# A change to a kernel

A Trainium2 kernel in Tile. Each change is traced through the code before it is run; then its result is given, and at the end why.

## The inputs

From the reference program:

~~~python
D_MODEL = 1024
BATCH = 1
SEQ = 256
DEPTH = 2
N_A_LAYERS = DEPTH // 2
N_B_LAYERS = DEPTH - N_A_LAYERS
D_FF = 256 * ((8 * D_MODEL // 3 + 255) // 256)
CONV_WIDTH = 3
HEAD_DIM = 64
N_HEADS = D_MODEL // (2 * HEAD_DIM)
Q_BLOCK = 128
EPS = 1e-6
LAMBDA_STD = 0.1
DEPTH_2 = 1
A_HEADS = 4
A_DK = 128
A_DV = 128
A_CHUNK = 64
A_QK_W = A_HEADS * A_DK
A_V_W = A_HEADS * A_DV
B_HEADS = 8
B_KV_GROUPS = 2
B_HPG = B_HEADS // B_KV_GROUPS
B_HEAD_DIM = 64
B_Q_W = B_HEADS * B_HEAD_DIM
B_KV_W = B_KV_GROUPS * B_HEAD_DIM
CMP_LEN = 32
CMP_STRIDE = 16
CMP_HIDDEN = 256
SEL_LEN = 64
SEL_TOPK = 16
WINDOW = 512
FORCE_SCORE = 1e4
NEG = -1e30
ROPE_THETA = 500000.0
ROT_DIM = B_HEAD_DIM // 4
D_FF_2 = 4 * D_MODEL
IN_SIZES = [A_QK_W, A_QK_W, A_V_W, A_V_W,
            B_Q_W, 6 * B_KV_W, 3 * B_HEADS,
            2 * D_MODEL]
N_IN = int(sum(IN_SIZES))
SPLIT_POINTS = [int(v) for v in np.cumsum(IN_SIZES)[:-1]]
_drawn_inputs = setup_inputs
def setup_inputs(seed=0):
    out = dict(first_inputs(seed))
    for name, value in second_inputs(seed + 1).items():
        if name != "x":
            out[name + "_2"] = value
    return out
def setup_inputs(seed=0):
    import zlib
    import numpy as np
    out = dict(_drawn_inputs(seed))
    spreads = {}
    factors = {'g_kv': 3.3,
     'g_subln': 4.71,
     'norm1_g_2': 7.3,
     'lb_param_2': 4.169,
     'hgrn_norm_g_2': 8.0,
     'cmp_pe_k_2': 23.133,
     'cmp_pe_v_2': 50.597,
     'cmp_w1_k_2': 3.743,
     'cmp_w2_k_2': 3.594,
     'norm2_g_2': 16.845,
     'final_g_2': 7.725}
    for name, (base, spread) in spreads.items():
        noise = np.random.default_rng([zlib.crc32(name.encode()), seed]).standard_normal(out[name].shape)
        drawn = base * np.exp(spread * noise) if base else spread * noise
        out[name] = __import__('jax').numpy.asarray(drawn.astype(out[name].dtype))
    for name, factor in factors.items():
        out[name] = (out[name] * factor).astype(out[name].dtype)
    return out
~~~

## The kernel

This version passes the check below. Parts that the changes do not touch are left out, as marked.

~~~python
import math
from contextlib import ExitStack, contextmanager
import numpy as np
import concourse.bass as bass
import concourse.tile as tile
from concourse import mybir
from concourse._compat import with_exitstack
F32 = mybir.dt.float32
F32R = mybir.dt.float32r
BF16 = mybir.dt.bfloat16
I32 = mybir.dt.int32
U8 = mybir.dt.uint8
AF = mybir.ActivationFunctionType
OP = mybir.AluOpType
AX = mybir.AxisListType
P = 128
T = 256
D = 1024
KD = D // P
FT = 22
FT2 = 32
LAG = 8
HB = 13
EPS = 1e-6
NEG = -1e30
LAMBDA_INIT = 0.8 - 0.6 * math.exp(-0.3)
MAGIC = 1.5 * 2.0 ** 23
PI_F = 3.1415925
GELU_C = math.sqrt(2.0 / math.pi)
C_ID, C_NEG, C_TRI, C_UP, C_IND, C_CADD, C_CBIN, C_FREQ, C_HH = 0, 128, 256, 384, 512, 514, 546, 578, 586
C_WC, C_SUB, C_NG, C_PE, C_W2K, C_W2V, C_LAM, C_N = 598, 622, 624, 752, 784, 1040, 1168, 1424
def _two_pi_parts():
    rest, parts = 2.0 * math.pi, []
    for _ in range(3):
        e = 2.0 ** (math.floor(math.log2(rest)) - 7)
        parts.append(math.floor(rest / e) * e)
        rest -= parts[-1]
    return parts + [rest]
TWO_PI_PARTS = _two_pi_parts()
# ... lines 40 to 44 left out
    same = i[:, None] // 64 == i[None, :] // 64
# ... lines 46 to 48 left out
    for tb in range(2):
# ... lines 50 to 58 left out
    def add(n, w=1024, src="w", side=False):
        for _ in range(n // 2):
            chunks.append((src, pos[src], w, side))
            pos[src] += 1
    def ffn(nf, per, nq=2):
        add(4 * nq, side=True)
        add(LAG * per - 4 * nq)
        for f in range(LAG, nf, 2):
            add(2 * per)
            add(2)
        add(LAG)
    ffn(FT, 2, 1)
    add(8, side=True)
# ... lines 72 to 80 left out
    add(4, w=792, src="kv")
    add(4)
    add(4, w=792, src="kv")
# ... lines 84 to 91 left out
    def __init__(self, c, h, l):
        self.c, self.h, self.l = c, h, l
class Stream:
    RAW = 3
    SLOTS = 10
# ... lines 97 to 101 left out
        self.chunks, _ = _plan()
# ... lines 103 to 110 left out
    def load(self, fine=0):
        while self.loaded < (fine or self.n) and self.loaded < self.RAW + self.n_lo // 2:
            c = self.loaded
            src, i, w, _ = self.chunks[c]
            t = self.raw_pool.tile([P, 2, 1024], F32, name=f"raw{c}", tag="raw")
            ap = self.srcs[src][i]
            if fine:
                for k in range(2):
                    self.nc.sync.dma_start(t[:, k, :w], ap[:, k])
            else:
                self.nc.sync.dma_start(t[:, :, :w], ap)
            self.raw[c] = t
            self.loaded += 1
    def views(self, i, part):
        c, s = divmod(i, 2)
        _, _, w, side = self.chunks[c]
        r, d = self.raw[c], self.parts[i][part]
        if not side:
            return r[:, s, :w], d[:, :w]
        return (r[:, :, s * 512:s * 512 + 512].rearrange("p s (k c) -> p s k c", k=4),
                d.rearrange("p (k s c) -> p s k c", k=4, s=2))
    def hi(self):
        i = self.n_hi
        if i >= 2 * self.n or (i >= self.SLOTS and i - self.SLOTS not in self.free):
            return False
        self.load()
        if i // 2 not in self.raw:
            return False
        self.parts[i] = tuple(self.hl_pool.tile([P, 1024], F32R, name=f"{t}{i}", tag=t) for t in ("wh", "wl"))
        r, h = self.views(i, 0)
        self.nc.scalar.activation(h, r, AF.Copy)
        self.n_hi += 1
        return True
    def lo(self):
        i = self.n_lo
        if i >= self.n_hi:
            return False
        r, h = self.views(i, 0)
        _, l = self.views(i, 1)
        self.nc.vector.tensor_tensor(l, r, h.bitcast(F32), op=OP.subtract)
        self.n_lo += 1
        self.load()
        return True
    def pump(self, n=1):
        for _ in range(n):
            self.hi()
            self.lo()
    def take(self, n=1):
        out = []
        for c in range(self.taken, self.taken + n):
            while self.n_lo < 2 * c + 2:
                k = self.n_lo
                self.pump()
                assert self.n_lo > k, c
            (h0, l0), (h1, l1) = self.parts[2 * c], self.parts[2 * c + 1]
            out.append(Chunk(c, (h0, h1), (l0, l1)))
        self.taken += n
        return out
    def done(self, ch, s=None):
        for k in (0, 1) if s is None else (s,):
            self.free.add(2 * ch.c + k)
@with_exitstack
def tile_model(ctx: ExitStack, tc: tile.TileContext, w, wkv, x_in, gains, cst_in, pos_in, lbp, out):
    nc = tc.nc
    pool = ctx.enter_context(tc.tile_pool(name="sb", bufs=1))
    raw_pool = ctx.enter_context(tc.tile_pool(name="raw", bufs=Stream.RAW))
    hl_pool = ctx.enter_context(tc.tile_pool(name="hl", bufs=Stream.SLOTS))
    psum = ctx.enter_context(tc.tile_pool(name="ps", bufs=2, space=bass.MemoryType.PSUM))
    uid = [0]
    def sb(shape, tag, dt=F32, bufs=1):
        uid[0] += 1
        return pool.tile(shape, dt, name=f"{tag}_{uid[0]}", tag=tag, bufs=bufs)
    def ps(tag, n=512):
        uid[0] += 1
        return psum.tile([P, n], F32, name=f"{tag}_{uid[0]}", tag=tag)
    def bcast(src, off, n):
        return bass.AP(tensor=src.tensor, offset=src.offset + off, ap=[[0, P], [1, n]])
    st = Stream(nc, raw_pool, hl_pool, {"w": w, "kv": wkv})
    g0 = sb([1, D], "gain", bufs=2)
    nc.gpsimd.dma_start(g0, gains[0:1, :])
    x = sb([P, 2, D], "x")
    nc.sync.dma_start(x[:, 0], x_in[0:P, :])
    cst = sb([P, C_LAM], "cst")
    nc.scalar.dma_start(cst[:, :P], cst_in[:, :P])
    ident = cst[:, C_ID:C_ID + P]
    ones = sb([1, P], "ct")
    nc.vector.memset(ones, 1.0)
# ... lines 198 to 202 left out
    def gain_load(i):
        g = sb([P, D], "gain", bufs=2)
        nc.sync.dma_start(g, bcast(gains, i * D, D))
        return g
    def rsqrt(ss, n, tag):
        k = ss.shape[-1]
        v = sb([P, k], tag + "v", bufs=2)
        r = sb([P, k], tag + "r", bufs=2)
        nc.vector.tensor_scalar(v, ss, 1.0 / n, EPS, op0=OP.mult, op1=OP.add)
        nc.gpsimd.tensor_tensor(r, v, half[:, :k], op=OP.pow)
        return r
    class Bound:
        def __init__(self, gpost, mul, gpre, kind="xt"):
            self.ids = (gpost, gpre)
            self.mul = mul
            self.kind = kind
            self.g = [None, None]
            self.xn = {}
            self.ss = {}
            self.v = {}
            self.t = {}
            self.r = {}
            self.xt = None
        def pre(self, n):
            return self.g[1][:, n * 512:(n + 1) * 512]
        def prep(self):
            for i in range(2):
                self.prep1(i)
        def prep1(self, i):
            if self.ids[i] is not None and self.g[i] is None:
                self.g[i] = gain_load(self.ids[i])
        def square(self, src, n, key):
            if n == 0:
                self.ss[key] = sb([P, 2], "ss", bufs=2)
            junk = sb([P, 512], "junk", BF16)
            nc.scalar.activation(junk, src, AF.Square, accum_out=self.ss[key][:, n:n + 1])
        def root(self, key, n):
            ss = self.ss[key]
            if n == 0:
                self.v[key] = sb([P, 2], "ssv", bufs=2)
                nc.vector.tensor_scalar(self.v[key][:, 0:1], ss[:, 0:1], 1.0 / D, EPS, op0=OP.mult, op1=OP.add)
                return
            v = self.v[key]
            nc.vector.scalar_tensor_tensor(v[:, 1:2], ss[:, 1:2], 1.0 / D, v[:, 0:1], op0=OP.mult, op1=OP.add)
            self.r[key] = sb([P, 1], "ssr", bufs=2)
            nc.gpsimd.tensor_tensor(self.r[key], v[:, 1:2], half[:, :1], op=OP.pow)
# ... lines 249 to 261 left out
        def c2(self, tb):
            if self.ids[0] is None:
                return
            r = self.r[tb]
            for n in range(2):
                c = slice(n * 512, (n + 1) * 512)
                nc.vector.scalar_tensor_tensor(x[:, tb, c], self.t[tb][:, c], r, x[:, tb, c], op0=OP.mult, op1=OP.add)
                self.square(x[:, tb, c], n, tb)
        def c0(self, tb):
            ss = sb([P, 2], "ss", bufs=2)
            v = sb([P, 2], "ssv", bufs=2)
            junk = sb([P, D], "junk", BF16)
            nc.scalar.activation(junk, x[:, tb], AF.Square, accum_out=ss[:, 0:1])
            nc.vector.tensor_scalar(v[:, 0:1], ss[:, 0:1], 1.0 / D, EPS, op0=OP.mult, op1=OP.add)
            self.r[tb] = sb([P, 1], "ssr", bufs=2)
            nc.gpsimd.tensor_tensor(self.r[tb], v[:, 0:1], half[:, :1], op=OP.pow)
        def gain(self, tb, n):
            c = slice(n * 512, (n + 1) * 512)
            nc.vector.tensor_tensor(self.xn[tb][:, c], x[:, tb, c], self.pre(n), op=OP.mult)
        def scale(self, tb, n):
            c = slice(n * 512, (n + 1) * 512)
            nc.vector.tensor_scalar(self.xn[tb][:, c], self.xn[tb][:, c], self.r[tb], None, op0=OP.mult)
        def c3a(self, tb):
            self.xn[tb] = sb([P, D], "tmp", bufs=2)
            for n in range(2):
                self.gain(tb, n)
                if self.ids[0] is not None:
                    self.root(tb, n)
        def c3b(self, tb):
            self.scale(tb, 0)
            self.scale(tb, 1)
        def c3(self, tb):
            self.c3a(tb)
            self.c3b(tb)
        def fill(self, tb):
            if self.kind is None:
                return
            if tb == 0:
                self.xt = XT(self.kind)
            self.xt.fill(tb, self.xn[tb])
    class XT:
        def __init__(self, kind):
            if kind == "xt":
                self.h = sb([P, KD, T], "xth", F32R)
                self.l = sb([P, KD, T], "xtl", F32R)
                self.tiles = None
            else:
                self.tiles = [(htile(), htile()) for _ in range(KD // 2)]
        def H(self, k, tb=None):
            v = self.h[:, k] if self.tiles is None else self.tiles[k // 2][0][:, k % 2]
            return v if tb is None else v[:, tb * P:(tb + 1) * P]
        def L(self, k, tb=None):
            v = self.l[:, k] if self.tiles is None else self.tiles[k // 2][1][:, k % 2]
            return v if tb is None else v[:, tb * P:(tb + 1) * P]
        def fill(self, tb, xn):
            cs = slice(tb * P, (tb + 1) * P)
            for hf in range(2):
                pt = ps("tr")
                for j in range(4):
                    k = hf * 4 + j
                    nc.tensor.transpose(pt[:, j * P:(j + 1) * P], xn[:, k * P:(k + 1) * P], ident)
                if self.tiles is None:
                    ks = slice(hf * 4, hf * 4 + 4)
                    v = pt.rearrange("p (k t) -> p k t", k=4)
                    nc.scalar.activation(self.h[:, ks, cs], v, AF.Copy)
                    nc.vector.tensor_tensor(self.l[:, ks, cs], v, self.h[:, ks, cs].bitcast(F32), op=OP.subtract)
                else:
                    for j in range(2):
                        h, l = (t[:, :, cs] for t in self.tiles[hf * 2 + j])
                        v = pt[:, j * 2 * P:(j + 1) * 2 * P].rearrange("p (k t) -> p k t", k=2)
                        nc.scalar.activation(h, v, AF.Copy)
                        nc.vector.tensor_tensor(l, v, h.bitcast(F32), op=OP.subtract)
    def mm(o, a, b, start, stop):
        nc.tensor.matmul(o, lhsT=a, rhs=b, start=start, stop=stop)
    def ws_piece(o, ch, s, xt, ks=range(KD)):
        ks = list(ks)
        wh, wl = ch.h[s], ch.l[s]
        for i, k in enumerate(ks):
            c = slice(k * P, (k + 1) * P)
            mm(o, wh[:, c], xt.H(k), i == 0, False)
            mm(o, wh[:, c], xt.L(k), False, False)
            mm(o, wl[:, c], xt.H(k), False, i == len(ks) - 1)
    def xs_mm(o, ah, al, bh, bl, start, stop):
        mm(o, ah, bh, start, False)
        mm(o, al, bh, False, False)
        mm(o, ah, bl, False, stop)
    def row(acc, tb, n, h, ch, s, start, stop):
        t = slice(tb * P, (tb + 1) * P)
        c = slice(n * 512, (n + 1) * 512)
        xs_mm(acc(tb, n), h[0][:, t], h[1][:, t], ch.h[s][:, c], ch.l[s][:, c], start, stop)
    def new_acc():
        t = [ps("acc", D).rearrange("p (t c) -> p t c", t=2) for _ in range(2)]
        return lambda tb, n: t[n][:, tb]
    last = {}
    def split(dst, src):
        last["act"] = nc.scalar.activation(dst[:, 0], src, AF.Copy).ins
        last["dve"] = nc.vector.tensor_tensor(dst[:, 1], src, dst[:, 0].bitcast(F32), op=OP.subtract).ins
    class Order:
        def __init__(self):
            self.at = 0
            self.prev = {}
        def mark(self, keep):
            traced = nc.cur_bb.bb.instructions
            for i in traced[self.at:]:
                if i.engine not in (nc.tensor.engine, nc.scalar.engine, nc.vector.engine, nc.gpsimd.engine):
                    continue
                if keep and i.engine in self.prev:
                    tc.add_manual_dep(
                        i, self.prev[i.engine],
                        mybir.DependencyInfo(mybir.DependencyClass.NoSync, mybir.DependencyReason.DATA),
                        reason="ordered")
                self.prev[i.engine] = i.name
            self.at = len(traced)
    order = Order()
    @contextmanager
    def ordered():
        order.mark(False)
        yield
        order.mark(True)
    def later(f):
        with tc.issue_after(last["act"]), tc.issue_after(last["dve"]):
            f()
    def htile():
        return sb([P, 2, T], "h", F32R, bufs=HB)
    def stage_ab(bd, evac, nq=2):
        xt = bd.xt
        chunks = st.take(2 * nq)
        with ordered():
            for tb in range(2):
                for q in range(nq):
                    o = ps("mm")
# ... lines 393 to 408 left out
    def silu_tok(stg):
        def f(q, tb, o):
            v = o.rearrange("p (f s t) -> p f s t", f=2, s=2)
            h = sb([P, 2, P], "h", F32, bufs=HB)
            ev = sb([P, D], "ev", bufs=2)
            s_ = ev[:, :T].rearrange("p (f t) -> p f t", f=2)
            nc.scalar.activation(s_, v[:, :, 0], AF.Silu)
            nc.vector.tensor_tensor(h, s_, v[:, :, 1], op=OP.mult)
            stg[q, tb] = h
        return f
    def relu_tok(stg):
        def f(q, tb, o):
            h = sb([P, 4, P], "h", F32, bufs=HB)
            ev = sb([P, D], "ev", bufs=2)
            nc.scalar.activation(ev[:, :512], o, AF.Relu)
            nc.vector.scalar_tensor_tensor(h.rearrange("p f t -> p (f t)"), o, 0.0, ev[:, :512], op0=OP.max, op1=OP.mult)
            stg[q, tb] = h
        return f
    def copy_tok(stg):
        def f(q, tb, o):
            h = sb([P, 4, P], "h", F32, bufs=HB)
            nc.scalar.activation(h.rearrange("p f t -> p (f t)"), o, AF.Copy)
            stg[q, tb] = h
        return f
    def ab_T(stg, per_q, f0, n=2):
        o = ps("tr").rearrange("p (s t) -> p s t", s=2)
        for i in range(n):
            q, j = divmod(f0 + i, per_q)
            for tb in range(2):
                nc.tensor.transpose(o[:, i, tb * P:(tb + 1) * P], stg[q, tb][:, j], ident)
        return o
    def ffn_evac(o):
        ev = sb([P, 4, T], "ev", bufs=2)
        s, hf = ev[:, 0], ev[:, 1]
        nc.scalar.activation(s, o[:, 0], AF.Silu)
        nc.vector.tensor_tensor(hf, s, o[:, 1], op=OP.mult)
        h = htile()
        split(h, hf)
        return h[:, 0], h[:, 1]
    def relu_evac(o):
        o = o[:, 0]
        ev = sb([P, 4, T], "ev", bufs=2)
        s, hf = ev[:, 0], ev[:, 1]
        nc.scalar.activation(s, o, AF.Relu)
        nc.vector.scalar_tensor_tensor(hf, o, 0.0, s, op0=OP.max, op1=OP.mult)
        h = htile()
        split(h, hf)
        return h[:, 0], h[:, 1]
    class Tail:
        def __init__(self, hs, chunks, acc, first, bd):
            self.hs, self.chunks, self.acc, self.first, self.bd = hs, chunks, acc, first, bd
            self.n = len(hs)
        def row(self, tb, i):
            last = i == self.n - 1
            for n in range(2):
                row(self.acc, tb, n, self.hs[i], self.chunks[i // 2], i % 2, self.first and i == 0, last)
                if last:
                    self.bd.c1(tb, self.acc(tb, n), n)
            if tb:
                st.done(self.chunks[i // 2], i % 2)
        def lead(self):
            with ordered():
                for i in range(self.n - 1):
                    self.row(0, i)
                    st.pump()
        def close(self, at=None, ahead=0):
            bd, n = self.bd, self.n
            at = n - 1 if at is None else at
            with ordered():
                for i in range(at, n):
                    self.row(0, i)
                rows = list(range(ahead, n - 1))
                for i in rows[:2]:
                    self.row(1, i)
                st.hi()
                bd.c2(0)
                bd.c3a(0)
                st.hi()
                st.lo()
                bd.c3b(0)
                for i in rows[2:4]:
                    self.row(1, i)
                    st.hi()
                    st.lo()
                for i in rows[4:]:
                    self.row(1, i)
                    st.hi()
                st.lo()
                bd.fill(0)
                self.row(1, n - 1)
                st.hi()
                st.lo()
                bd.c2(1)
                bd.c3a(1)
                st.lo()
                bd.c3b(1)
                while st.lo():
                    pass
    def tail(hs, chunks, acc, first, bd):
        t = Tail(hs, chunks, acc, first, bd)
        t.lead()
        t.close()
    def ffn(bd, nf, per, out_bd, hooks, nq=2):
        stg = {}
        stage_ab(bd, (silu_tok if per == 2 else relu_tok)(stg), nq)
        xt = bd.xt
        evac = ffn_evac if per == 2 else relu_evac
        acc = new_acc()
        na = 4 * nq // per
        pq = 4 // per
        hs = [None] * nf
        late = list(range(0, na, 2))
        def ab_pair(f0):
            o = ab_T(stg, pq, f0)
            for i in range(2):
                h = htile()
                split(h, o[:, i])
                hs[f0 + i] = (h[:, 0], h[:, 1])
        pend = []
        for f in range(na, nf):
            with ordered():
                o = ps("mm").rearrange("p (s t) -> p s t", s=2)
                for g in range(per):
# ... lines 532 to 534 left out
                    ch, s = pend.pop(0)
                    ws_piece(o[:, g], ch, s, xt)
                    st.pump()
                    st.done(ch, s)
# ... lines 539 to 556 left out
        tail(hs[nf - LAG:], st.take(LAG // 2), acc, False, out_bd)
    def conv(bd, out_bd):
        stg = {}
        stage_ab(bd, copy_tok(stg))
        xt = bd.xt
        got = {}
        def get(p):
            n = q = p // 2
            if q not in got:
                if n < 4:
                    got[n] = ab_T(stg, 4, 2 * n)
                else:
                    o = got[n] = ps("mm").rearrange("p (s t) -> p s t", s=2)
# ... lines 570 to 574 left out
                    if n == 4:
                        nc.scalar.activation(u2, o[:, 0], AF.Copy)
            return u2 if p == 8 else got[q][:, p % 2]
        u2 = sb([P, T], "u2")
        zs = [None] * KD
# ... lines 580 to 597 left out
        acc = new_acc()
        tail(zs, st.take(4), acc, True, out_bd)
    def section(o, xt, tb, chunks, n, at=None):
        for k in range(KD):
            if at and k in at:
                at[k]()
            ch = chunks[k // 4]
            c = slice((k % 2) * n, (k % 2 + 1) * n)
            s = (k // 2) % 2
            xs_mm(o[:, :n], xt.H(k, tb), xt.L(k, tb), ch.h[s][:, c], ch.l[s][:, c], k == 0, k == KD - 1)
    def finish(chunks, n=2):
        for ch in chunks:
            st.done(ch)
            st.pump(n)
    b0 = Bound(None, 1.0, None)
    st.load(1)
    nc.sync.dma_start(x[:, 1], x_in[P:, :])
    st.load()
    g0b = [ps("acc", D)[:, :512] for _ in range(2)]
    for n in range(2):
        mm(g0b[n], ones, g0[:, n * 512:(n + 1) * 512], True, True)
    b0.pre = lambda n: g0b[n]
    with ordered():
        b0.c0(0)
        b0.c3(0)
        st.pump(1)
        st.pump(1)
        b0.c0(1)
        b0.fill(0)
        b0.c3(1)
        st.pump(2)
    def small_constants():
# ... lines 630 to 638 left out
        nc.vector.tensor_tensor(lam_p, lam_v[:, :, 0], lam_v[:, :, 1], op=OP.mult)
        nc.vector.tensor_reduce(lam_s, lam_p, axis=AX.X, op=OP.add)
        lam_e = sb([P, 2], "lame")
        nc.scalar.activation(lam_e, lam_s, AF.Exp)
        nc.vector.tensor_tensor(neglam, lam_e[:, 1:2], lam_e[:, 0:1], op=OP.subtract)
        nc.vector.tensor_scalar(neglam, neglam, -LAMBDA_INIT, None, op0=OP.add)
# ... lines 645 to 649 left out
        for tb in range(2):
# ... lines 651 to 667 left out
    negm = cst[:, C_NEG:C_NEG + P]
# ... lines 669 to 677 left out
    def kv_gain():
        kvb.prep1(1)
    def kv_pre():
        with ordered():
            for tb in range(2):
                kvb.c0(tb)
                kvb.c3(tb)
    def kv_fill():
        for tb in range(2):
            kvb.fill(tb)
# ... lines 688 to 691 left out
    def v_part(s, tb):
        if tb == 0:
            vch[s] = st.take(2)
        o = ps("mm")
        section(o, kvt, tb, vch[s], 512)
        nc.scalar.activation(v[:, tb, s * 512:(s + 1) * 512], o, AF.Copy)
        if tb:
            finish(vch[s])
# ... lines 700 to 705 left out
    def att_kq(h):
        ch = st.take()[0]
        o = ps("mm").rearrange("p (s t) -> p s t", s=2)
        ws_piece(o[:, 0], ch, 0, kvt)
        st.pump(1)
        ws_piece(o[:, 1], ch, 1, qx)
        st.done(ch)
        kq = sb([P, 2, T], "opair", bufs=2)
        nc.scalar.activation(kq[:, 0], o[:, 0], AF.Copy)
        nc.scalar.activation(kq[:, 1], o[:, 1], AF.Copy, scale=0.125)
        st.pump(1)
        return kq
    def att_scores(h, kq):
        sc = ps("acc", D).rearrange("p (c k) -> p c k", c=2)
        for c in range(2):
            r = slice(c * 64, c * 64 + 64)
            mm(sc[:, c, 0:256], kq[r, 1, P:], kq[r, 0], True, True)
            mm(sc[:, c, 256:384], kq[r, 1, :P], kq[r, 0, :P], True, True)
        return sc
    def att_soft(h, sc):
        ev = sb([P, D], "ev", bufs=2)
        dg = sc[:, :, 128:384].rearrange("p c (a k) -> p c a k", a=2)
        nc.vector.tensor_tensor(dg, dg, negm[:, None, None, :].to_broadcast([P, 2, 2, P]), op=OP.add)
        nm = sb([P, 4], "nm", bufs=2)
        p = ev[:, :768].rearrange("p (c k) -> p c k", c=2)
        sm = sb([P, 4], "sm", bufs=2)
        spans = (slice(0, 256), slice(256, 384))
        for i, sp in enumerate(spans):
            nc.vector.tensor_reduce(nm[:, 2 * i:2 * i + 2], sc[:, :, sp], axis=AX.X, op=OP.max, negate=True)
        for i, sp in enumerate(spans):
            for c in range(2):
                q = 2 * i + c
                nc.scalar.activation(p[:, c, sp], sc[:, c, sp], AF.Exp, bias=nm[:, q:q + 1], accum_out=sm[:, q:q + 1])
        r = sb([P, 4], "smr", bufs=2)
        nc.vector.reciprocal(r, sm)
        rl = sb([P, 4], "rl", bufs=2)
        nc.vector.tensor_scalar(rl, r, neglam, None, op0=OP.mult)
        at = sb([P, D], "tmp", bufs=2)
        for i, sp in enumerate(spans):
            nc.vector.tensor_scalar(p[:, 1, sp], p[:, 1, sp], rl[:, 2 * i + 1:2 * i + 2], None, op0=OP.mult)
            nc.vector.scalar_tensor_tensor(at[:, sp], p[:, 0, sp], r[:, 2 * i:2 * i + 1], p[:, 1, sp],
                                           op0=OP.mult, op1=OP.add)
        return at
    def att_T(h):
        pt = ps("tr")
        a = aa[h]
        for j in range(3):
            nc.tensor.transpose(pt[:, j * P:(j + 1) * P], a[:, j * P:(j + 1) * P], ident)
        nc.scalar.activation(a[:, 384:768], pt[:, :384], AF.Copy)
    def att_av(h):
        aT = aa[h][:, 384:768]
        o = ps("tr")
        hc = slice(h * P, (h + 1) * P)
        mm(o[:, 0:P], aT[:, 256:], v[:, 0, hc], True, True)
        mm(o[:, P:2 * P], aT[:, 0:P], v[:, 0, hc], True, False)
        mm(o[:, P:2 * P], aT[:, P:2 * P], v[:, 1, hc], False, True)
        i = h % 2 * 2
        ss = sb([P, 2], "oss", bufs=2)
        junk = sb([P, T], "junk", BF16)
        for b in range(2):
            c = slice(b * P, (b + 1) * P)
            nc.scalar.activation(junk[:, c], o[:, c], AF.Square, accum_out=ss[:, b:b + 1])
        r = rsqrt(ss, P, "ro")
        nc.vector.tensor_tensor(opairs[h // 2][:, i:i + 2], o[:, :T].rearrange("p (a b) -> p a b", a=2),
                                r[:, :, None].to_broadcast([P, 2, P]), op=OP.mult)
    oxb = {}
    def att_out(pr):
        hh, ll = htile(), htile()
        oxb[pr] = (hh, ll)
        op = opairs[pr]
        pt = ps("tr")
        for j in range(4):
            nc.tensor.transpose(pt[:, j * P:(j + 1) * P], op[:, j], ident)
        vv = pt.rearrange("p (h t) -> p h t", h=2)
        nc.scalar.activation(hh, vv, AF.Copy, scale=gsub_s)
        nc.vector.scalar_tensor_tensor(ll, vv, gsub_s, hh.bitcast(F32), op0=OP.mult, op1=OP.subtract)
    b5 = Bound(9, 1.0, 10)
    aa = {}
    for h in range(8):
        if h in (5, 6):
            v_part(1, h - 5)
        kq = att_kq(h)
        if h == 7:
            att_out(0)
            att_out(1)
            b5.prep()
        if h >= 2:
            att_T(h - 2)
        sc = att_scores(h, kq)
        if h >= 2:
            att_av(h - 2)
        aa[h] = att_soft(h, sc)
    acc0 = [ps("mm") for _ in range(2)]
    acc1 = []
    def acc(tb, n):
        if tb and not acc1:
            acc1.extend(ps("acc", D)[:, :512] for _ in range(2))
        return (acc0, acc1)[tb][n]
    wo = Tail([None] * KD, st.take(4), acc, True, b5)
    def outs(pr):
        for k in (2 * pr, 2 * pr + 1):
            wo.hs[k] = tuple(t[:, k % 2] for t in oxb[pr])
    outs(0)
    outs(1)
    with ordered():
        wo.row(0, 0)
        wo.row(0, 1)
        att_T(6)
        wo.row(0, 2)
        att_av(6)
        wo.row(0, 3)
        att_T(7)
        wo.row(1, 0)
        st.pump()
        att_av(7)
        att_out(2)
        outs(2)
        wo.row(1, 1)
        wo.row(0, 4)
        att_out(3)
        outs(3)
        wo.row(0, 5)
        st.pump()
    wo.close(at=6, ahead=2)
    b6 = Bound(11, 0.5, 13)
    ffn(b5, FT, 2, b6, {14: b6.prep})
# ... lines 832 to 834 left out
    hd = bq[:, :, :1280].rearrange("p t (h d) -> p t h d", d=64)
    hv = lambda t: t.rearrange("p (h c) -> p h c", h=4)
    def rope(vw, tb, shape):
        ix = (slice(None), tb) + (None,) * (len(shape) - 2) + (slice(None),)
        c = cos[ix].to_broadcast(shape)
        s = sin[ix].to_broadcast(shape)
        n = len(shape) - 1
        t1 = vw[(slice(None),) * n + (slice(0, 8),)]
# ... lines 843 to 852 left out
    def proj(dst, tb, chs, n, at=None):
        o = ps("mm")
        section(o, xt, tb, chs, n, at)
        nc.scalar.activation(dst, o[:, :n], AF.Copy)
    ch_1 = st.take(2)
    ch_q = st.take(2)
    for tb in range(2):
# ... lines 860 to 866 left out
    for tb in range(2):
# ... lines 868 to 873 left out
    def dup_T(tb, starts):
        du = sb([P, 4, 2, 64], "opair", bufs=2)
        for i, h in enumerate(starts):
            nc.vector.tensor_copy(du[:, 2 * i:2 * i + 2], hd[:, tb, h:h + 2, None, :].to_broadcast([P, 2, 2, 64]))
        pt = ps("tr")
        for j in range(4):
            nc.tensor.transpose(pt[:, j * P:(j + 1) * P], du[:, j].rearrange("p a d -> p (a d)"), ident)
        return hv(pt)
    for tb in range(2):
        cs = slice(tb * P, (tb + 1) * P)
        nc.scalar.activation(cT[:, :, cs], dup_T(tb, (8, 10)), AF.Copy)
    for tb in range(2):
# ... lines 886 to 894 left out
    for tb in range(2):
# ... lines 896 to 915 left out
    for tb in range(2):
# ... lines 917 to 924 left out
    CM = 66
    def cmp_hidden(s):
        o = ps("mm")
# ... lines 928 to 947 left out
    def cmp_gelu():
        nc.vector.tensor_tensor(gl[1], gl[0], gl[0], op=OP.mult)
        nc.vector.tensor_scalar(gl[1], gl[1], 0.044715, 1.0, op0=OP.mult, op1=OP.add)
        nc.vector.tensor_tensor(gl[1], gl[1], gl[0], op=OP.mult)
        nc.scalar.activation(gl[2], gl[1], AF.Tanh, scale=GELU_C)
        nc.vector.tensor_scalar(gl[2], gl[2], 0.5, 0.5, op0=OP.mult, op1=OP.add)
        nc.vector.tensor_tensor(gl[0], gl[0], gl[2], op=OP.mult)
        ge = gl[0].rearrange("p (s m g n) -> p s m g n", s=2, m=2, g=2)
        nc.gpsimd.memset(gpad, 0.0)
        for hh in range(4):
            nc.vector.tensor_copy(gpad[:, :, :, hh, 0:15], ge[:, 1])
# ... lines 959 to 980 left out
    def cmp_scores(tb, g):
# ... lines 982 to 990 left out
        mx = sb([P, 4], "pcm")
        nc.vector.tensor_tensor(t_, ov, ca[:, None, :].to_broadcast([P, 4, 15]), op=OP.add)
        nc.vector.tensor_reduce(mx, t_, axis=AX.X, op=OP.max)
        nc.vector.tensor_tensor(t_, t_, mx[:, :, None].to_broadcast([P, 4, 15]), op=OP.subtract)
        nc.scalar.activation(t_, t_, AF.Exp)
        nc.vector.tensor_tensor(pc[:, :, :15], t_, cb[:, None, :].to_broadcast([P, 4, 15]), op=OP.mult)
        nc.vector.tensor_reduce(ssum[:, tb, 4 * g:4 * g + 4, 0], pc[:, :, :15], axis=AX.X, op=OP.add)
    def cmp_T(tb, g):
        pt = ps("tr")
        nc.tensor.transpose(pt[:, :P], pcs[(2 * tb + g) % 2].rearrange("p h c -> p (h c)"), ident)
        t_ = sb([P, P], "pcT", bufs=2)
        nc.scalar.activation(t_, pt[:, :P], AF.Copy)
        pcT[tb, g] = t_
    def weight(co, tb, h, n, b0_, b1_):
        nc.vector.tensor_scalar(co, ssum[:, tb, h:h + n, b0_:b1_], 1e-30, None, op0=OP.max)
        nc.vector.reciprocal(co, co)
        gv = gates[:, tb].rearrange("p (h b) -> p h b", b=3)[:, h:h + n, b0_:b1_]
        nc.vector.tensor_tensor(co, co, gv, op=OP.mult)
    def cmp_av(tb, g):
        o = ps("tr")
        mm(o[:, :T], pcT[tb, g], vc[:, g], True, True)
        co = sb([P, 4, 1], "coc", bufs=2)
        weight(co, tb, 4 * g, 4, 0, 1)
        t_ = sb([P, 4, 64], "ct", bufs=1)
        nc.vector.tensor_tensor(t_, o[:, :T].rearrange("p (h d) -> p h d", h=4), co.to_broadcast([P, 4, 64]), op=OP.mult)
        y = yb[tb][:, T * g:T * g + T].rearrange("p (h d) -> p h d", h=4)
        nc.vector.tensor_tensor(y, y, t_, op=OP.add)
    pp, pT, avp = {}, {}, {}
    def nsa_scores(i):
        tb, h = divmod(i, 8)
        g = h // 4
        nk = (tb + 1) * P
        r = slice((h % 2) * 64, (h % 2) * 64 + 64)
        cs = slice(tb * P, (tb + 1) * P)
        sc = ps("acc", D).rearrange("p (b c) -> p b c", b=2)
        for b_ in range(2):
            mm(sc[:, b_, :nk], qkT(h // 2)[r, cs], qkT(4 + 2 * b_ + g)[r, :nk], True, True)
        return sc
    def nsa_soft(i, sc):
        tb, h = divmod(i, 8)
        nk = (tb + 1) * P
        dg = sc[:, :, nk - P:nk]
        nc.vector.tensor_tensor(dg, dg, negm[:, None, :].to_broadcast([P, 2, P]), op=OP.add)
        nm = sb([P, 2], "nnm", bufs=2)
        nc.vector.tensor_reduce(nm, sc[:, :, :nk], axis=AX.X, op=OP.max, negate=True)
        p = sb([P, 2, T], "h", bufs=HB)
        for b_ in range(2):
            nc.scalar.activation(p[:, b_, :nk], sc[:, b_, :nk], AF.Exp, bias=nm[:, b_:b_ + 1],
                                 accum_out=ssum[:, tb, h, 1 + b_:2 + b_])
        pp[i] = p
    def nsa_T(i):
        tb, h = divmod(i, 8)
        nb = tb + 1
        pt = ps("tr")
        for b_ in range(2):
            for kb in range(nb):
                j = b_ * nb + kb
                nc.tensor.transpose(pt[:, j * P:(j + 1) * P], pp[i][:, b_, kb * P:(kb + 1) * P], ident)
        t_ = sb([P, 512], "h", bufs=HB)
        nc.scalar.activation(t_[:, :2 * nb * P], pt[:, :2 * nb * P], AF.Copy)
        pT[i] = t_
    def nsa_av(i):
        tb, h = divmod(i, 8)
# ... lines 1054 to 1075 left out
        def part(tb, dst=dst, box=box):
            if tb == 0:
                box["c"] = st.take(2)
            proj(dst[:, tb], tb, box["c"], 512)
            if tb:
                finish(box["c"])
            else:
                st.pump(2)
        fill += [lambda part=part: part(0), lambda part=part: part(1)]
    at_ = {}
    def at(i, f, *a):
        at_.setdefault(i, []).append((f, a))
# ... lines 1088 to 1092 left out
        tb, g = divmod(n, 2)
# ... lines 1094 to 1111 left out
    mgs = []
    def mg_piece():
        if len(mgs) == KD:
            return
        o = ps("mm").rearrange("p (s t) -> p s t", s=2)
# ... lines 1117 to 1123 left out
        nc.scalar.activation(g_, o, AF.Copy)
        mgs.append(g_)
    hw = sb([P, 2, 1304], "big").rearrange("p a b -> p (a b)")
    kk = hw[:, 0:1024].rearrange("p (t c) -> p t c", t=2)
# ... lines 1128 to 1130 left out
    mx = sb([P, 512], "junk")
    nc.vector.tensor_tensor(mx, lbt[:, 0], lbt[:, 1], op=OP.max)
    nc.vector.tensor_tensor(lbt, lbt, mx[:, None, :].to_broadcast([P, 2, 512]), op=OP.subtract)
    nc.scalar.activation(lbt, lbt, AF.Exp)
    mx = sb([P, 512], "junk")
    nc.vector.tensor_tensor(mx, lbt[:, 0], lbt[:, 1], op=OP.add)
# ... lines 1137 to 1140 left out
    for tb in range(2):
# ... lines 1142 to 1149 left out
    ss_ = sb([P, 2, 4, P], "ev", bufs=2)
    S = [ss_[:, 0], ss_[:, 1]]
    dec = sb([P, 2, 4, 2], "dec")
    tri = cst[:, C_TRI:C_TRI + P]
    up = cst[:, C_UP:C_UP + P]
    ind = cst[:, C_IND:C_IND + 2]
    kvp = {}
    def hg_sums(tb):
        o = ps("tr")
        mm(o, tri, af[:, tb], True, True)
        o2 = ps("tr")
        mm(o2, up, af[:, tb], True, True)
        od = ps("acc", D)
        for h in range(4):
            mm(od[:, 2 * h:2 * h + 2], af[:, tb, h * P:(h + 1) * P], ind, True, True)
        nc.scalar.activation(eb, o, AF.Exp)
        nc.scalar.activation(enb, o, AF.Exp, scale=-1.0)
        nc.scalar.activation(erem, o2, AF.Exp)
        nc.scalar.activation(dec[:, tb], od[:, :8].rearrange("p (h c) -> p h c", h=4), AF.Exp)
        nc.vector.tensor_tensor(aq[:, tb], aq[:, tb], eb, op=OP.mult)
        nc.vector.tensor_tensor(enb, kk[:, tb], enb, op=OP.mult)
        nc.vector.tensor_tensor(kk[:, tb], kk[:, tb], erem, op=OP.mult)
    def hg_T(tb):
        for src, dst in ((aq[:, tb], qdT), (enb, kdT)):
            pt = ps("tr")
            for h in range(4):
                nc.tensor.transpose(pt[:, h * P:(h + 1) * P], src[:, h * P:(h + 1) * P], ident)
            nc.scalar.activation(dst, hv(pt), AF.Copy)
            if dst is qdT:
                nc.scalar.activation(qz[:, :, 0, 0:64], hv(pt)[:, :, 0:64], AF.Copy)
                nc.scalar.activation(qz[:, :, 1, 64:], hv(pt)[:, :, 64:], AF.Copy)
    def hg_attn(tb):
        o = hv(ps("tr"))
        for h in range(4):
            mm(o[:, h], kdT[:, h], qdT[:, h], True, True)
        nc.vector.copy_predicated(am, trim, o)
        for c in range(2 - tb):
            o = hv(ps("acc", D)[:, :512])
            r = slice(c * 64, c * 64 + 64)
            for h in range(4):
                mm(o[:, h], kk[r, tb, h * P:(h + 1) * P], av_[r, tb, h * P:(h + 1) * P], True, True)
            kvp[2 * tb + c] = o
    def hg_state(n_):
        sn = S[(n_ + 1) % 2]
        if n_ == 0:
            nc.scalar.activation(sn, kvp[0], AF.Copy)
        else:
            tb, c = divmod(n_, 2)
            for h in range(4):
                nc.vector.scalar_tensor_tensor(sn[:, h], S[n_ % 2][:, h], dec[:, tb, h, c:c + 1], kvp[n_][:, h],
                                               op0=OP.mult, op1=OP.add)
    def hg_out(tb):
        oo = hv(ps("tr"))
        for h in range(4):
            mm(oo[:, h], am[:, h], av_[:, tb, h * P:(h + 1) * P], True, False)
            if tb:
                mm(oo[:, h], qz[:, h, 0], S[0][:, h], False, False)
            mm(oo[:, h], qz[:, h, 1], S[1][:, h], False, True)
        sq = sb([P, 4, P], "junk")
        nc.scalar.activation(sq, oo, AF.Square)
        ssq = sb([P, 4], "hss", bufs=2)
        nc.vector.tensor_reduce(ssq, sq, axis=AX.X, op=OP.add)
        r_ = rsqrt(ssq, P, "rh")
        nc.vector.tensor_tensor(ot, oo, r_[:, :, None].to_broadcast([P, 4, P]), op=OP.mult)
        nc.vector.tensor_tensor(ag[:, tb], ot.rearrange("p h c -> p (h c)"), ag[:, tb], op=OP.mult)
    hg_sums(0)
# ... lines 1216 to 1219 left out
    for tb in range(2):
        gv = hv(ag[:, tb])
        nc.gpsimd.tensor_tensor(gv, gv, ngb[:, None, :].to_broadcast([P, 4, P]), op=OP.mult)
    mg_piece()
    hg_attn(0)
# ... lines 1225 to 1233 left out
    hg_out(1)
    class YX:
        def __init__(self, h, l, off):
            self.h, self.l, self.off = h, l, off
        def H(self, k):
            return self.h[:, k - self.off]
        def L(self, k):
            return self.l[:, k - self.off]
    def y_T(th, tl, tb, src):
        cs = slice(tb * P, (tb + 1) * P)
        pt = ps("tr")
        for j in range(4):
            nc.tensor.transpose(pt[:, j * P:(j + 1) * P], src[:, j * P:(j + 1) * P], ident)
        vv = hv(pt)
        nc.scalar.activation(th[:, :, cs], vv, AF.Copy)
        nc.vector.tensor_tensor(tl[:, :, cs], vv, th[:, :, cs].bitcast(F32), op=OP.subtract)
    yb_h, yb_l = (sb([P, 4, T], "tmp", F32R, bufs=2) for _ in range(2))
    for tb in range(2):
        y_T(yb_h, yb_l, tb, yb[tb])
    while len(mgs) < KD:
        mg_piece()
    for g_ in mgs:
        nc.scalar.activation(g_, g_, AF.Sigmoid)
    brs = st.take(4)
    ya_h, ya_l = sb([P, KD, T], "xth", F32R)[:, :4], sb([P, KD, T], "xtl", F32R)[:, :4]
    ob = [ps("acc", D).rearrange("p (m t) -> p m t", m=4) for _ in range(2)]
    for m in range(KD):
        ws_piece(ob[m // 4][:, m % 4], brs[m // 2], m % 2, YX(yb_h, yb_l, 4), range(4, 8))
        nc.vector.tensor_tensor(mgs[m][:, 1], mgs[m][:, 1], ob[m // 4][:, m % 4], op=OP.mult)
    ms = []
    for m in range(KD):
        o = ps("mm")[:, :T]
        if m == 0:
            for tb in range(2):
                y_T(ya_h, ya_l, tb, ag[:, tb])
        ws_piece(o, brs[m // 2], m % 2, YX(ya_h, ya_l, 0), range(0, 4))
        if m % 2:
            st.done(brs[m // 2])
            st.pump(2)
        ev = sb([P, 4, T], "ev", bufs=2)
        nc.vector.tensor_tensor(ev[:, 0], mgs[m][:, 0], o, op=OP.mult)
        nc.vector.tensor_tensor(ev[:, 2], ev[:, 0], mgs[m][:, 1], op=OP.add)
        h = htile()
        split(h, ev[:, 2])
        ms.append((h[:, 0], h[:, 1]))
    b7.prep()
    acc = new_acc()
    tail(ms, st.take(4), acc, True, b7)
    class Final(Bound):
        def c1(self, tb, acc, n):
            Bound.c1(self, tb, acc, n)
            if n == 0:
                self.t[tb] = sb([P, D], "tmp", bufs=2)
                nc.vector.tensor_tensor(self.t[tb][:, :512], x[:, tb, :512], self.pre(0), op=OP.mult)
        def c3a(self, tb):
            pass
        def c3b(self, tb):
            o, r = self.t[tb], self.r[tb]
            nc.scalar.activation(o[:, :512], o[:, :512], AF.Copy, scale=r)
            nc.vector.scalar_tensor_tensor(o[:, 512:], x[:, tb, 512:], r, self.pre(1), op0=OP.mult, op1=OP.mult)
            nc.scalar.dma_start(out[0, tb * P:(tb + 1) * P, :512], o[:, :512])
            nc.sync.dma_start(out[0, tb * P:(tb + 1) * P, 512:], o[:, 512:])
    b8 = Final(None, 1.0, 15, None)
    ffn(b7, FT2, 1, b8, {20: b8.prep})
_OUT = ((1, T, D), "float32")
def _pack(v):
    f = np.float32
    _, nchunks = _plan()
    w = np.empty((nchunks, P, 2, 1024), f)
    pos = 0
    def put(a):
        nonlocal pos
        w[pos // 2:(pos + len(a)) // 2] = a.reshape(-1, 2, P, 1024).transpose(0, 2, 1, 3)
        pos += len(a)
    def cols(a):
        k, n = a.shape
        return a.reshape(k // P, P, n // P, P).transpose(2, 1, 0, 3).reshape(n // P, P, k)
    def rows(a):
        return a.reshape(a.shape[0] // P, P, a.shape[1])
    def sect(a):
        n = a.shape[1]
        return a.reshape(4, 2, P, n).transpose(0, 2, 1, 3).reshape(4, P, 2 * n)
    def ffn(ups, down):
        nf = ups[0].shape[1] // P
        u = np.stack([cols(a) for a in ups], 1)
        dn = rows(down)
        put(u[:LAG].reshape(-1, P, 1024))
        for i in range(LAG, nf, 2):
            put(u[i:i + 2].reshape(-1, P, 1024))
            put(dn[i - LAG:i - LAG + 2])
        put(dn[nf - LAG:])
    def glu(l, j):
        ffn([v["w_ffn_gate"][l, j], v["w_ffn_up"][l, j]], v["w_ffn_down"][l, j])
# ... lines 1327 to 1334 left out
    kq = np.stack([cols(kv[:, :1024]), cols(v["w_q"][0])], 1).reshape(16, P, 1024)
# ... lines 1336 to 1358 left out
    def const(at, a):
        cst[:, at:at + a.shape[-1]] = a
# ... lines 1361 to 1381 left out
def kernel(**inputs):
# ... lines 1383 to 1387 left out
    for name, a in arrays.items():
        feeds[f"in_{name}_dram"] = a
        args.append(nc.dram_tensor(f"in_{name}_dram", a.shape, mybir.dt.from_np(a.dtype), kind="ExternalInput").ap())
    args.append(nc.dram_tensor("out_0_dram", _OUT[0], mybir.dt.from_np(np.dtype(_OUT[1])), kind="ExternalOutput").ap())
# ... lines 1392 to 1396 left out
~~~

## The check

Each version is built for the chip and then run in the instruction-level simulator with its race detector on. The run must end, and the outputs must be finite and agree with the reference within bounds. A version can fail by a data race, a semaphore race, a deadlock, NaN or inf, wrong values, a read of memory that it has not written, or a refusal by the build. The simulator fills memory that was never written with NaN and refuses most reads of bytes that still belong to an earlier tile. Tile gives a tile its slot at its first write; tiles of one tag take their slots in the order in which the code first writes them, while other ready work may be reordered; a deadlock over slots is found when the kernel is built.

## Change 1, to the kernel above

~~~diff
--- before.py
+++ after.py
@@ -180,9 +180,9 @@
     def sb(shape, tag, dt=F32, bufs=1):
         uid[0] += 1
         return pool.tile(shape, dt, name=f"{tag}_{uid[0]}", tag=tag, bufs=bufs)
-    def ps(tag, n=512):
+    def ps(tag):
         uid[0] += 1
-        return psum.tile([P, n], F32, name=f"{tag}_{uid[0]}", tag=tag)
+        return psum.tile([P, 512], F32, name=f"{tag}_{uid[0]}", tag=tag, bufs=4 if tag == "acc" else 2)
     def bcast(src, off, n):
         return bass.AP(tensor=src.tensor, offset=src.offset + off, ap=[[0, P], [1, n]])
     st = Stream(nc, raw_pool, hl_pool, {"w": w, "kv": wkv})
@@ -350,8 +350,8 @@
         c = slice(n * 512, (n + 1) * 512)
         xs_mm(acc(tb, n), h[0][:, t], h[1][:, t], ch.h[s][:, c], ch.l[s][:, c], start, stop)
     def new_acc():
-        t = [ps("acc", D).rearrange("p (t c) -> p t c", t=2) for _ in range(2)]
-        return lambda tb, n: t[n][:, tb]
+        t = [ps("acc") for _ in range(4)]
+        return lambda tb, n: t[2 * tb + n]
     last = {}
     def split(dst, src):
         last["act"] = nc.scalar.activation(dst[:, 0], src, AF.Copy).ins
@@ -474,33 +474,30 @@
         def close(self, at=None, ahead=0):
             bd, n = self.bd, self.n
             at = n - 1 if at is None else at
+            rows = list(range(ahead, n))
             with ordered():
                 for i in range(at, n):
                     self.row(0, i)
-                rows = list(range(ahead, n - 1))
-                for i in rows[:2]:
-                    self.row(1, i)
+                self.row(1, rows[0])
                 st.hi()
                 bd.c2(0)
                 bd.c3a(0)
-                st.hi()
+                bd.c3b(0)
+                for i in rows[1:5]:
+                    self.row(1, i)
+                    if i < rows[4]:
+                        st.hi()
                 st.lo()
-                bd.c3b(0)
-                for i in rows[2:4]:
-                    self.row(1, i)
-                    st.hi()
-                    st.lo()
-                for i in rows[4:]:
-                    self.row(1, i)
-                    st.hi()
                 st.lo()
                 bd.fill(0)
+                for i in rows[5:-1]:
+                    st.hi()
+                    self.row(1, i)
+                st.lo()
+                st.lo()
                 self.row(1, n - 1)
-                st.hi()
-                st.lo()
                 bd.c2(1)
                 bd.c3a(1)
-                st.lo()
                 bd.c3b(1)
                 while st.lo():
                     pass
@@ -613,7 +610,7 @@
     st.load(1)
     nc.sync.dma_start(x[:, 1], x_in[P:, :])
     st.load()
-    g0b = [ps("acc", D)[:, :512] for _ in range(2)]
+    g0b = [ps("acc") for _ in range(2)]
     for n in range(2):
         mm(g0b[n], ones, g0[:, n * 512:(n + 1) * 512], True, True)
     b0.pre = lambda n: g0b[n]
@@ -716,26 +713,28 @@
         st.pump(1)
         return kq
     def att_scores(h, kq):
-        sc = ps("acc", D).rearrange("p (c k) -> p c k", c=2)
+        sc = [ps("acc") for _ in range(2)]
         for c in range(2):
             r = slice(c * 64, c * 64 + 64)
-            mm(sc[:, c, 0:256], kq[r, 1, P:], kq[r, 0], True, True)
-            mm(sc[:, c, 256:384], kq[r, 1, :P], kq[r, 0, :P], True, True)
+            mm(sc[c][:, 0:256], kq[r, 1, P:], kq[r, 0], True, True)
+            mm(sc[c][:, 256:384], kq[r, 1, :P], kq[r, 0, :P], True, True)
         return sc
     def att_soft(h, sc):
         ev = sb([P, D], "ev", bufs=2)
-        dg = sc[:, :, 128:384].rearrange("p c (a k) -> p c a k", a=2)
-        nc.vector.tensor_tensor(dg, dg, negm[:, None, None, :].to_broadcast([P, 2, 2, P]), op=OP.add)
+        for c in range(2):
+            dg = sc[c][:, 128:384].rearrange("p (a k) -> p a k", a=2)
+            nc.vector.tensor_tensor(dg, dg, negm[:, None, :].to_broadcast([P, 2, P]), op=OP.add)
         nm = sb([P, 4], "nm", bufs=2)
         p = ev[:, :768].rearrange("p (c k) -> p c k", c=2)
         sm = sb([P, 4], "sm", bufs=2)
         spans = (slice(0, 256), slice(256, 384))
-        for i, sp in enumerate(spans):
-            nc.vector.tensor_reduce(nm[:, 2 * i:2 * i + 2], sc[:, :, sp], axis=AX.X, op=OP.max, negate=True)
-        for i, sp in enumerate(spans):
-            for c in range(2):
+        for c in range(2):
+            for i, sp in enumerate(spans):
                 q = 2 * i + c
-                nc.scalar.activation(p[:, c, sp], sc[:, c, sp], AF.Exp, bias=nm[:, q:q + 1], accum_out=sm[:, q:q + 1])
+                nc.vector.tensor_reduce(nm[:, q:q + 1], sc[c][:, sp], axis=AX.X, op=OP.max, negate=True)
+            for i, sp in enumerate(spans):
+                q = 2 * i + c
+                nc.scalar.activation(p[:, c, sp], sc[c][:, sp], AF.Exp, bias=nm[:, q:q + 1], accum_out=sm[:, q:q + 1])
         r = sb([P, 4], "smr", bufs=2)
         nc.vector.reciprocal(r, sm)
         rl = sb([P, 4], "rl", bufs=2)
@@ -799,7 +798,7 @@
     acc1 = []
     def acc(tb, n):
         if tb and not acc1:
-            acc1.extend(ps("acc", D)[:, :512] for _ in range(2))
+            acc1.extend(ps("acc") for _ in range(2))
         return (acc0, acc1)[tb][n]
     wo = Tail([None] * KD, st.take(4), acc, True, b5)
     def outs(pr):
@@ -1022,7 +1021,7 @@
         nk = (tb + 1) * P
         r = slice((h % 2) * 64, (h % 2) * 64 + 64)
         cs = slice(tb * P, (tb + 1) * P)
-        sc = ps("acc", D).rearrange("p (b c) -> p b c", b=2)
+        sc = ps("acc").rearrange("p (b c) -> p b c", b=2)
         for b_ in range(2):
             mm(sc[:, b_, :nk], qkT(h // 2)[r, cs], qkT(4 + 2 * b_ + g)[r, :nk], True, True)
         return sc
@@ -1159,7 +1158,7 @@
         mm(o, tri, af[:, tb], True, True)
         o2 = ps("tr")
         mm(o2, up, af[:, tb], True, True)
-        od = ps("acc", D)
+        od = ps("acc")
         for h in range(4):
             mm(od[:, 2 * h:2 * h + 2], af[:, tb, h * P:(h + 1) * P], ind, True, True)
         nc.scalar.activation(eb, o, AF.Exp)
@@ -1184,7 +1183,7 @@
             mm(o[:, h], kdT[:, h], qdT[:, h], True, True)
         nc.vector.copy_predicated(am, trim, o)
         for c in range(2 - tb):
-            o = hv(ps("acc", D)[:, :512])
+            o = hv(ps("acc"))
             r = slice(c * 64, c * 64 + 64)
             for h in range(4):
                 mm(o[:, h], kk[r, tb, h * P:(h + 1) * P], av_[r, tb, h * P:(h + 1) * P], True, True)
@@ -1256,10 +1255,10 @@
         nc.scalar.activation(g_, g_, AF.Sigmoid)
     brs = st.take(4)
     ya_h, ya_l = sb([P, KD, T], "xth", F32R)[:, :4], sb([P, KD, T], "xtl", F32R)[:, :4]
-    ob = [ps("acc", D).rearrange("p (m t) -> p m t", m=4) for _ in range(2)]
+    ob = [ps("acc").rearrange("p (m t) -> p m t", m=2) for _ in range(4)]
     for m in range(KD):
-        ws_piece(ob[m // 4][:, m % 4], brs[m // 2], m % 2, YX(yb_h, yb_l, 4), range(4, 8))
-        nc.vector.tensor_tensor(mgs[m][:, 1], mgs[m][:, 1], ob[m // 4][:, m % 4], op=OP.mult)
+        ws_piece(ob[m // 2][:, m % 2], brs[m // 2], m % 2, YX(yb_h, yb_l, 4), range(4, 8))
+        nc.vector.tensor_tensor(mgs[m][:, 1], mgs[m][:, 1], ob[m // 2][:, m % 2], op=OP.mult)
     ms = []
     for m in range(KD):
         o = ps("mm")[:, :T]
~~~

### Trace

1. The hunks in order.
- `ps`: every PSUM tile becomes [P,512] fp32; tag "acc" gets 4 slots, other tags 2.
- `new_acc`: four "acc" tiles, indexed `2 * tb + n`.
- `Tail.close`: new order of `row`, `st.hi`, `st.lo`, `bd.c2/c3a/c3b/fill`; touches tags "wh", "wl", "raw", "tmp", "tr".
- `g0b`: two whole "acc" tiles.
- `att_scores`: two tiles `sc[c]`.
- `att_soft`: mask add, max and Exp per `c`; index `q` into `nm`, `sm`.
- `acc1`: two whole tiles.
- `nsa_scores`: the view [P,2,512] becomes [P,2,256].
- `hg_sums`: `od` is one bank.
- `hg_attn`: `o` is one whole tile.
- `ob`: four tiles of [P,2,256].

2. PSUM space. The Trainium skill, "PSUM — Partial Sum Buffer", gives 8 banks of 2 KiB per partition. Before: "acc" 2 slots × 4 KiB = 4 banks, "mm" 2, "tr" 2. After: 4 × 1 + 2 + 2 = 8 banks, the same total.

3. Does a caller still pass a second argument to `ps`? The diff changes eight `ps("acc", D)` sites: `new_acc`, `g0b`, `att_scores`, `acc1`, `nsa_scores`, `od`, `hg_attn`, `ob`. No printed site remains. The `ps` calls in `cmp_scores`, `nsa_av` and `cmp_out` are left out.

4. `new_acc` shapes. `row` writes `acc(tb, n)` from `ch.h[s][:, c]` with `c` 512 wide; `t[2*tb+n]` is [P,512], indices 0..3. Each (tb,n) group owns a bank, with `start` only on its first `mm` in `xs_mm`, so no start clears another group's bits.

5. Does the order of first writes to "acc" cause a slot cycle? In `tail(zs, ..., True, ...)`, `lead` writes t[0], t[1]; `close` writes t[2], t[3] at `self.row(1, rows[0])`. Four tiles, four slots, and the earlier holders have all readers traced earlier. In attention, `sc(h)` takes two slots and is read in `att_soft(h)` before `att_scores(h+2)` needs them. `acc1` first writes at `wo.row(1, 0)`, taking the slots of `sc(6)`, read in the loop already. `kvp[0]`, `kvp[1]`, `kvp[2]` and `od` had 2 slots and now have 4, which only loosens the rotation. `ob[m // 2]` for m = 0, 3, 7 is tile 0, 1, 3, half 0, 1, 1; each is read by the multiply that follows. The FFN rows before `tail` are left out.

6. Row coverage in `close`, n = 8 (`LAG` = 8, `KD` = 8), ahead = 0. `rows` = 0..7. Issued for tb = 1: `rows[0]` = 0, `rows[1:5]` = 1..4, `rows[5:-1]` = 5, 6, then `n - 1` = 7. Each once, ascending; `start` goes with i = 0 when `first`, `last` with i = 7.

7. With `wo.close(at=6, ahead=2)`: `rows` = [2,3,4,5,6,7]. tb = 0 rows 6, 7; then row 2; `rows[1:5]` = 3,4,5,6; `rows[4]` = 6 exists; `rows[5:-1]` is empty; then row 7. Rows (1,0) and (1,1) were issued earlier. Nothing is doubled or dropped. `wo.hs[6]`, `wo.hs[7]` are set by `outs(3)` before `close`.

8. Moved `bd.c3b(0)`: who writes its inputs? `c3a` writes `self.xn[0]` in `gain` and `self.r[0]` in `root(tb, 1)`; `scale` follows, as before with one `hi`/`lo` pair fewer between. `bd.fill(0)` still follows `c3b(0)`. For `Final`, `c3b` reads `self.t[0]` and `self.r[0]`, set through `c1` in `row(0, 7)`, which comes first. `Bound.c1` is left out.

9. Can `st.hi()` take a slot whose rows are not yet traced? It returns False unless `i - self.SLOTS` is in `self.free`, and `st.done` runs only after `row(1, i)`. Let the tail's parts be B..B+7. `lead` can advance `hi` to B+9. In `close`: row 0 frees B, `hi` makes B+10; rows 1,2,3 give B+11..B+13; row 4 has no `hi`; the `hi` before row 5 makes B+14 (B+4 free), before row 6 B+15. Every reused slot's readers precede the copy.

10. `lo` count: two before `fill(0)`, two after, then `while st.lo()` drains to `n_hi`. A `raw` slot is reloaded only when `self.loaded < self.RAW + self.n_lo // 2`, after both halves are read. With `n_lo` = B+10, chunks below B/2+8 are loaded, covering parts to B+15; otherwise `hi` returns False harmlessly. `take` pumps any missing parts, and B+6, B+7 are free by then, so its assert holds for parts to B+17. The old code issued 8 `hi`, the new 6; `st.take(2 * nq)` with nq = 2 needs B+8..B+15. For `wo`, the five-call pattern shrinks to four `hi`; all eight parts are free at the end, and `take` makes up the rest.

11. Can the `ordered()` chain close a cycle? `mark(True)` adds an edge from each tensor, scalar, vector or gpsimd instruction to the one traced before it on the same engine. Data edges and slot releases also point to earlier-traced instructions: ACT `hi` waits on PE rows traced before it; PE transposes in `fill(0)` wait on DVE `scale`, traced earlier; the "xth" write in `fill(0)` waits on readers of the prior `xt`, which precede the tail. `fill(0)` now comes before rows 5, 6. For kind "xt" it takes no "h" slot. For another kind it would take `htile()` slots while `hs[5..7]` still have readers ahead. The tail bounds printed (`b5`, `b6`) use the default "xt", `b8` uses None; the remaining bounds are defined in omitted lines.

12. `att_soft` indices. Old: `nm[:, 2i:2i+2]` held c = 0,1, so q = 2i+c. New: c=0 writes q = 0, 2; c=1 writes q = 1, 3, all before their Exp. `sm` gets four columns before `reciprocal(r, sm)`. `r[:, 2i]` is c = 0 and `rl[:, 2i+1]` is c = 1, matching. `dg` is columns 128:384 as [P,2,128], written by the two matmuls over 0:256 and 256:384; one PSUM input, fp32 write, `negm` from SBUF. The reduce input [P,256] into [P,1] is a free-axis reduce on DVE.

13. Bank conflict in `att_soft`? Bank `sc[0]`: DVE add, two reduces, then ACT Exp reads that depend on `nm` columns 0 and 2. The Exp for q = 0 and the reduce for q = 2 touch disjoint columns of one bank; Tile serializes two engines on one bank of a tile. DVE on `sc[1]` overlaps ACT on `sc[0]`, a different bank.

14. Row tiles. The same PSUM page warns that TensorE writes from different row tiles may not share a bank at once. In `att_scores`, c = 0 uses rows 0:64, c = 1 rows 64:128, each in its own tile. In `nsa_scores` both `b_` halves now share one bank, but `r` depends on `h` only, so both use one row tile. For tb = 1, nk = 256: columns 0:256 and 256:512; for tb = 0, 0:128 and 256:384. Both are `True, True`; the second start clears bits, not data, and nothing accumulates. `nsa_soft` reads only `:nk`.

15. `od[:, 2h:2h+2]` reaches column 8. `ob` packs two groups per bank; `ws_piece` for half 0 stops before half 1 starts, and the DVE read between is serialized by bank.

16. Weighing. No printed line gives a fault. The riskiest new access is the pair of matmuls into one bank in `nsa_scores`, closed by `r = slice((h % 2) * 64, (h % 2) * 64 + 64)`. Residual risk: the earlier `bd.fill(0)` against "h" slots, then an omitted `ps` caller, both build-time failures. The forecast is a pass.

Verdict before the run: it passes the check (chance of passing: 80 in 100).

### Result

The version passed the check. It also gave the right result on a Trainium2 chip.

## Why change 1 passed

A near version failed with a data race:

~~~text
PsumBankConflict: PSUM bank conflict (core 0): PE WRITE(acc_462_7234) and the earlier PE WRITE(acc_462_7234) both use PSUM bank 2, partitions 0-31, and nothing orders them: the earlier instruction is PE instruction #4885 and engine PE is only synchronized with PE instructions through #4870. PSUM collision: two Tensor Engine matmuls from different row tiles (stationary operands at SBUF partitions 0 and 64, tiling mode 64x128) write the same PSUM bank quadrant (partitions 0-127 and 0-127) without ordering. The PE array runs different row tiles of one tiling mode concurrently; on trn2 this is NRT error 1004 (PSUM_COLLISION) at 4 or more fp32 columns per matmul and silently wrong sums at 1-2 col [cut]
~~~

From that version to this one:

~~~diff
--- before.py
+++ after.py
@@ -714,16 +714,14 @@
         return kq
     def att_scores(h, kq):
-        sc = []
-        for qs, ks in ((slice(P, T), slice(0, T)), (slice(0, P), slice(0, P))):
-            o = ps("acc")[:, :2 * ks.stop].rearrange("p (c k) -> p c k", c=2)
-            for c in range(2):
-                r = slice(c * 64, c * 64 + 64)
-                mm(o[:, c], kq[r, 1, qs], kq[r, 0, ks], True, True)
-            sc.append(o)
+        sc = [ps("acc") for _ in range(2)]
+        for c in range(2):
+            r = slice(c * 64, c * 64 + 64)
+            mm(sc[c][:, 0:256], kq[r, 1, P:], kq[r, 0], True, True)
+            mm(sc[c][:, 256:384], kq[r, 1, :P], kq[r, 0, :P], True, True)
         return sc
     def att_soft(h, sc):
         ev = sb([P, D], "ev", bufs=2)
-        for o in sc:
-            dg = o[:, :, -P:]
+        for c in range(2):
+            dg = sc[c][:, 128:384].rearrange("p (a k) -> p a k", a=2)
             nc.vector.tensor_tensor(dg, dg, negm[:, None, :].to_broadcast([P, 2, P]), op=OP.add)
         nm = sb([P, 4], "nm", bufs=2)
@@ -731,10 +729,11 @@
         sm = sb([P, 4], "sm", bufs=2)
         spans = (slice(0, 256), slice(256, 384))
-        for i in range(2):
-            nc.vector.tensor_reduce(nm[:, 2 * i:2 * i + 2], sc[i], axis=AX.X, op=OP.max, negate=True)
-        for i, sp in enumerate(spans):
-            for c in range(2):
+        for c in range(2):
+            for i, sp in enumerate(spans):
                 q = 2 * i + c
-                nc.scalar.activation(p[:, c, sp], sc[i][:, c], AF.Exp, bias=nm[:, q:q + 1], accum_out=sm[:, q:q + 1])
+                nc.vector.tensor_reduce(nm[:, q:q + 1], sc[c][:, sp], axis=AX.X, op=OP.max, negate=True)
+            for i, sp in enumerate(spans):
+                q = 2 * i + c
+                nc.scalar.activation(p[:, c, sp], sc[c][:, sp], AF.Exp, bias=nm[:, q:q + 1], accum_out=sm[:, q:q + 1])
         r = sb([P, 4], "smr", bufs=2)
         nc.vector.reciprocal(r, sm)
~~~

The riskiest place was `att_scores`. Once `ps` shrank every "acc" tile to one bank, the two banks of the old `sc` had to be divided some way. The two matmuls for `c` = 0 and 1 take their stationary operand from `kq[r, 1, ...]` with `r = slice(c * 64, c * 64 + 64)`, so from SBUF partitions 0 and 64: different row tiles.

The deciding rule comes from the Trainium skill, "PSUM — Partial Sum Buffer": different row tiles may not write one bank at once, and software must keep them apart. The message states the same rule.

The line that keeps it right is `sc = [ps("acc") for _ in range(2)]` with writes to `sc[c]`: one tile, so one bank, per row tile. The old kernel was protected because `c` selected a 512-column half of a two-bank tile.

The near version divided by query block instead. One `ps("acc")` tile `o` took `mm(o[:, c], kq[r, 1, qs], kq[r, 0, ks], True, True)` for both `c`. The message names partitions 0 and 64, tiling mode 64x128, and one tile, `acc_462_7234`, in bank 2. PE instruction #4885 is likely the `c` = 0 matmul and the refused write the `c` = 1 one. The message gives error 1004 for this on trn2; no chip run of the near version is shown.

The trace in hindsight. Step 14 decided it: it applied the row-tile rule to `att_scores` and found each `c` in its own tile. Step 16 ranked `nsa_scores` riskiest; the near version failed in `att_scores`.

Step 3: "eight `ps("acc", D)` sites" is true; with `new_acc`, `g0b`, `att_scores`, `acc1`, `nsa_scores`, `od`, `hg_attn` and `ob` listed, the count of eight holds, so that step stands. Step 10: "the five-call pattern shrinks to four `hi`" is false; for `wo` the old `close` issues six (1+1+2+1+1), the new four.

Steps 3, 5, 8 and 11 rested on left-out lines. The pass settles both open doubts: no omitted two-argument `ps` caller, no slot deadlock from the earlier `bd.fill(0)`.

To carry over. When a two-bank PSUM tile is split into one-bank tiles, list for each tile the start partitions of the stationary operands of the matmuls that write it; matmuls from different row tiles of one tiling mode that would write the same PSUM bank quadrant without ordering need separate tiles.
